# A change to a kernel

A Trainium2 kernel in Tile. Each change is traced through the code before it is run; then its result is given, and at the end why.

## The inputs

From the reference program:

~~~python
D_MODEL = 1024
BATCH = 1
SEQ = 256
DEPTH = 2
N_A = DEPTH // 2
N_B = DEPTH - N_A
N_META = 16
POOL_WINDOWS = (2, 4, 8, 16)
N_POOL_GROUPS = len(POOL_WINDOWS)
POOL_GROUP_DIM = D_MODEL // N_POOL_GROUPS
MAX_WINDOW = max(POOL_WINDOWS)
N_HEADS = 8
QK_NOPE_DIM = 128
QK_ROPE_DIM = 64
V_HEAD_DIM = 128
Q_LORA_RANK = 384
KV_LORA_RANK = 256
ROPE_THETA = 10000.0
ATTN_SCALE = (QK_NOPE_DIM + QK_ROPE_DIM) ** -0.5
Q_BLOCK = 128
N_EXPERT_GROUPS = 4
EXPERTS_PER_GROUP = 8
N_EXPERTS = N_EXPERT_GROUPS * EXPERTS_PER_GROUP
TOP_K_IN_GROUP = 2
D_EXPERT = 256
MOE_GROUP_ROWS = 256
RMS_EPS = 1e-6
NEG_INF = -1e30
D_FF = 2816
NORM_EPS = 1e-6
NSA_HEADS = 8
NSA_KV_HEADS = 2
NSA_GROUP = NSA_HEADS // NSA_KV_HEADS
NSA_HEAD_DIM = 64
CMP_BLOCK = 32
CMP_STRIDE = 16
SEL_BLOCK = 64
SEL_TOPK = 16
WINDOW = 512
FORCE_SCORE = 1e4
SSD_HEADS = 16
SSD_HEAD_DIM = 64
SSD_D_INNER = SSD_HEADS * SSD_HEAD_DIM
SSD_GROUPS = 2
SSD_STATE = 128
SSD_CONV = 4
SSD_CHUNK = 128
SSD_NORM_EPS = 1e-5
def setup_inputs(seed=0):
    out = dict(first_inputs(seed))
    for name, value in second_inputs(seed + 1).items():
        if name != "x":
            out[name + "_2"] = value
    return out
def setup_inputs(seed=0):
    import zlib
    import numpy as np
    out = dict(_drawn_inputs(seed))
    spreads = {}
    factors = {'b_q_norm': 3.362,
     'router_g_bias': 3.202,
     'a_cmp_pe_k_2': 191.128,
     'a_cmp_pe_v_2': 8.0,
     'c_w1_2': 8.0,
     'c_w2_2': 8.0,
     'c_ln_b_2': 5.739,
     'c_k_k_2': 7.438}
    for name, (base, spread) in spreads.items():
        noise = np.random.default_rng([zlib.crc32(name.encode()), seed]).standard_normal(out[name].shape)
        drawn = base * np.exp(spread * noise) if base else spread * noise
        out[name] = __import__('jax').numpy.asarray(drawn.astype(out[name].dtype))
    for name, factor in factors.items():
        out[name] = (out[name] * factor).astype(out[name].dtype)
    return out
~~~

## The kernel

This version passes the check below. Parts that the changes do not touch are left out, as marked.

~~~python
import math
from contextlib import ExitStack, contextmanager
import numpy as np
import concourse.bass as bass
import concourse.tile as tile
from concourse import mybir
F32 = mybir.dt.float32
R32 = mybir.dt.float32r
BF16 = mybir.dt.bfloat16
I32 = mybir.dt.int32
AF = mybir.ActivationFunctionType
OP = mybir.AluOpType
AX = mybir.AxisListType
PSUM = bass.MemoryType.PSUM
P = 128
D = 1024
S = 256
NM = 16
L = S + NM
KD = D // P
NE = 32
CAP = 32
NG = NE // 4
NF = 22
NEG = -1e30
def blocks(w):
# ... lines 27 to 32 stand in the diff
        out.append(np.ascontiguousarray(b[i:i + 16].transpose(1, 0, 2)).reshape(-1))
    return np.concatenate(out)
def pad_cols(w, n):
    return np.concatenate([w, np.zeros((w.shape[0], n - w.shape[1]), w.dtype)], 1)
def cols(v):
    v = np.asarray(v).reshape(-1)
    return v.reshape(-1, P).T
VECS1 = [("a_norm", 8), ("a_scale", 8), ("kv_norm", 8), ("kv_lat", 2), ("b_norm", 8), ("q_norm", 3),
         ("ffn0", 8), ("ffn1", 8)]
TAB = [("ident", 128), ("pcol", 8)]
# ... lines 43 to 49 stand in the diff
XT = 8
WINDOWS = (2, 4, 8, 16)
def offsets(spec):
    out, o = {}, 0
    for n, k in spec:
# ... lines 55 to 57 left out
def tables():
    i = np.arange(P)
    inv = 10000.0 ** (-np.arange(0, 64, 2, dtype=np.float32) / np.float32(64))
    ang = np.arange(L, dtype=np.float32)[:, None] * inv.astype(np.float32)[None, :]
# ... lines 62 to 66 left out
    t = {
        "ident": np.eye(P),
        "mask": np.where(np.arange(L)[None, :] - 144 <= i[:, None], 0.0, NEG),
# ... lines 70 to 74 left out
    t["cmask"] = ok.reshape(P, 32)
    t["cadd"] = np.where(ok, 0.0, NEG).reshape(P, 32)
    t["upto"] = i[:, None] <= i[None, :]
    t["after"] = i[:, None] > i[None, :]
    same = (i[:, None] // 64) == (i[None, :] // 64)
# ... lines 80 to 85 left out
    return {name: np.concatenate([t[n].astype(np.float32) for n, _ in tab], 1)
            for name, tab in (("tab", TAB), ("taba", TABA), ("tabm", TABM), ("tabr", TABR))}
def bands():
    s, t = np.arange(L)[:, None], np.arange(L)[None, :]
    out = []
    for o, n, m in ((0, P, 144), (P, P, 144), (2 * P, 16, 16)):
# ... lines 92 to 94 left out
        out.append(pad_rows(b.reshape(n, -1), P))
    out.append((np.arange(P)[:, None] < np.arange(P)[None, :]).astype(np.float32))
    return np.ascontiguousarray(np.concatenate(out, 1))
def fm(a):
    n, d = a.shape
    return np.ascontiguousarray(a.T.reshape(d // P, P, n).transpose(1, 0, 2))
def pack1(a):
# ... lines 102 to 105 left out
    v = [a["a_norm"][0], a["a_scale"][0], a["kv_norm"], a["kv_lat_norm"], a["b_norm"][0], a["b_q_norm"][0],
# ... lines 107 to 110 left out
    o["a_w"] = np.ascontiguousarray(a["a_w"][0].reshape(4, 2, P, 256).transpose(2, 0, 1, 3)).reshape(-1)
    r = np.concatenate([a["router_g"], a["router_e"]], 2)
    o["wr"] = np.ascontiguousarray(r.reshape(2, KD, P, 36).transpose(2, 0, 1, 3))
    o["br"] = np.concatenate([a["router_g_bias"], a["router_e_bias"]], 1)
    gu = np.concatenate([a["w_gate"], a["w_up"]], 3).reshape(2, NG, 4, 2, 4, P, 512)
# ... lines 116 to 125 stand in the diff
        o[f"w_o{g}"] = blocks(a["b_w_o"][0][512 * g:512 * g + 512])
    return o
VECS2 = [("final", 8)] + [(f"n{l}{i}", 8) for l in range(2) for i in range(6)] + [
    ("conv", 48), ("convb", 12), ("dskip", 8), ("ssdn", 8), ("mu", 48), ("w0", 8), ("a0", 8), ("kk", 8), ("ka", 8),
    ("rk", 8), ("lnb", 8)]
def ffn_gu(g, u):
    K, M = g.shape
    b = np.stack([w.reshape(K // P, P, M // P, P).transpose(2, 0, 1, 3) for w in (g, u)], 1)
    return tiles(b.reshape(-1, P, P))
def rows_major(w):
    K, M = w.shape
    return np.ascontiguousarray(w.reshape(-1, 2048 // M, P, M).transpose(0, 2, 1, 3)).reshape(-1)
def pad_rows(w, n):
    return np.concatenate([w, np.zeros((n - w.shape[0], w.shape[1]), w.dtype)], 0)
def pack2(a):
    o = {}
    for l in range(2):
        for f in (1, 2):
            o[f"gu{l}{f}"] = ffn_gu(a[f"ffn{f}_w_gate_2"][l], a[f"ffn{f}_w_up_2"][l])
            o[f"dn{l}{f}"] = blocks(a[f"ffn{f}_w_down_2"][l])
# ... lines 146 to 151 left out
    gd = pad_cols(np.concatenate([pad_cols(w[:, 1280:z0], 32), w[:, d0:]], 1), P)
# ... lines 153 to 155 left out
    o["w_in"] = blocks(np.concatenate([gd] + xz + [kv[0], kv[2], kv[4], kv[1], kv[3], kv[5], w[:, hq]], 1))
    wo = a["ab_w_out_2"][0]
    o["w_outs"] = blocks(wo[512:])
    o["w_outa"] = blocks(wo[hq])
    o["pw1"] = np.ascontiguousarray(np.stack([a[f"a_cmp_w1_{n}_2"][0].reshape(16, P, 64).transpose(1, 0, 2)
                                              for n in "kv"], 1)).reshape(-1)
    o["pw2"] = np.ascontiguousarray(np.stack([a[f"a_cmp_w2_{n}_2"][0] for n in "kv"], 1))
    o["ppe"] = np.ascontiguousarray(np.stack([a[f"a_cmp_pe_{n}_2"][0].reshape(16, P).T for n in "kv"], 1))
# ... lines 164 to 173 left out
    o["cw_k"] = blocks(a["c_w_k_2"][0])
    o["cw_r"] = rows_major(a["c_w_r_2"][0])
    o["cw_v"] = np.ascontiguousarray(a["c_w_v_2"][0].reshape(KD, P, 4, S).transpose(2, 1, 0, 3)).reshape(-1)
    wo = a["c_w_o_2"][0]
    o["cw_o0"], o["cw_o1"] = blocks(wo[:512]), blocks(wo[512:])
    o["cwa1"] = rows_major(np.concatenate([pad_cols(a[f"c_{n}1_2"][0], 128) for n in "wa"], 1))
    o["cg1"] = rows_major(pad_cols(a["c_g1_2"][0], 256))
    o["cwa2"] = np.concatenate([pad_rows(a[f"c_{n}2_2"][0], 128) for n in "wa"], 1).reshape(-1)
    o["cg2"] = blocks(pad_rows(a["c_g2_2"][0], 256))
# ... lines 183 to 185 left out
def setup(tc, st, I):
    c = Ctx()
    c.tc, c.nc, c.I = tc, tc.nc, I
    nc = c.nc
    c.cst = st.enter_context(tc.tile_pool(name="cst", bufs=1))
    c.ps = st.enter_context(tc.tile_pool(name="ps", bufs=1, space=PSUM))
# ... lines 192 to 195 left out
    c.eps6 = c.cst.tile([P, 1], F32, name="eps6")
    nc.vector.memset(c.eps6, 1e-6)
    c.t = {}
    c.places, c.place = [], 0
    c.halves, c.half = [], 0
# ... lines 201 to 209 left out
def wtile(c):
    c.place += 1
    p, tag = c.places[c.place % len(c.places)]
    return p.tile([P, 2048], F32, tag=tag, name="w")
def table(c, pool, name, spec):
    c.t.update(vecs(c, name, spec, pool))
def vecs(c, name, spec, pool):
    off, n = offsets(spec)
    t = pool.tile([P, n], F32, name=name)
    c.nc.sync.dma_start(t, c.I[name])
    return {k: t[:, o:o + w] for k, (o, w) in off.items()}
def bank(c):
    c.n += 1
    c.turn += 1
    i = c.rot[c.turn % len(c.rot)]
    return c.ps.tile([P, 512], F32, tag=f"ps{i}", name=f"p{c.n}")
@contextmanager
def kept(c, n):
    rot, out = c.rot, []
    for i in rot[-n:]:
# ... lines 230 to 232 left out
        out.append(f)
# ... lines 234 to 236 left out
def weave(source, most):
    live, now, n = [], 0.0, 0
    while True:
        while len(live) < most:
            g = source()
            if g is None:
                break
            live.append([now, n, g])
# ... lines 245 to 250 left out
        if y is None:
# ... lines 252 to 255 left out
def wload(c, name, i, n=2048):
    t = wtile(c)
    a = c.I[name]
    c.nc.sync.dma_start(t[:, :n], bass.AP(tensor=a.tensor, offset=a.offset + i * P * 2048, ap=[[n, P], [1, n]]))
    return t
@contextmanager
def halves(c, n):
    with c.tc.tile_pool(name=f"hl{c.n}", bufs=1, side="right") as p:
        old = c.halves
        c.halves = old + [(p, len(old) + i) for i in range(n)]
        yield
        c.halves = old
def split(c, w, o, n=1024, place=None):
    if place is None:
        c.half += 1
        place = c.half
    p, i = c.halves[place % len(c.halves)]
    h = p.tile([P, 1024], R32, tag=f"wh{i}", name="wh")
    l = p.tile([P, 1024], R32, tag=f"wl{i}", name="wl")
    c.last = [c.nc.scalar.activation(h[:, :n], w[:, o:o + n], AF.Copy),
              c.nc.vector.tensor_tensor(l[:, :n], w[:, o:o + n], h[:, :n], op=OP.subtract)]
    return h, l
def mm3(c, out, wh, wl, ah, al, start, stop):
    mm = c.nc.tensor.matmul
    mm(out, wh, ah, start=start, stop=False, skip_group_check=True)
# ... lines 281 to 288 stand in the diff
    def part(self, i, place=None):
        if i not in self.p:
            if i and i - 1 not in self.p:
                self.part(i - 1)
            if i % 2 == 0:
                self.w = wload(self.c, self.name, i // 2, min(16, self.nb - 8 * i) * P)
            if self.free and place is None:
                n, more = -(-self.nb // 8), len(self.c.halves) - self.free
                if i >= n - more:
                    place = self.free + i - (n - more)
                elif i >= n - more - self.free:
                    place = i - (n - more - self.free)
            with ExitStack() as st:
                for b in self.behind:
                    st.enter_context(self.c.tc.issue_after(b.ins))
                self.p[i] = split(self.c, self.w, i % 2 * 1024, min(8, self.nb - 8 * i) * P, place)
            self.behind = self.c.last
        return self.p[i]
    def ahead(self, n):
        c, old = self.c, self.c.places
        c.places = old[:BASE]
        for i in range(n):
# ... lines 311 to 330 stand in the diff
    for m in range(M):
        p = bank(c)
        with ExitStack() as st:
            if then and m == M - 1:
                d.part((M * K - 1) // 8)
                then.ahead(AHEAD)
                for i in c.last:
                    st.enter_context(c.tc.issue_after(i.ins))
            d.col(m, p[:, :N], src)
            evac(m, p[:, :N])
        if late and m:
            late(m - 1)
        if fill:
            fill(m)
    if late:
        late(M - 1)
def toks(N):
    return [(t, t * P, min(P, N - t * P)) for t in range(-(-N // P))]
def rows_rstd(c, pool, xs, n, out):
    nc = c.nc
    s = pool.tile([P, 2], F32, name="ss", bufs=3)
    for i, x in enumerate(xs):
        junk = pool.tile([P, 1024], F32, name="junk")
        nc.scalar.activation(junk[:n, :x.shape[-1]], x, AF.Square, accum_out=s[:n, i:i + 1])
    if len(xs) > 1:
        nc.vector.tensor_tensor(s[:n, :1], s[:n, :1], s[:n, 1:], op=OP.add)
    nc.scalar.activation(out, s[:n, :1], AF.Sqrt, bias=c.eps6[:n], scale=1.0 / D)
    nc.vector.reciprocal(out, out)
def spread(c, pool, p, tk, dim, eps):
    nc = c.nc
    col = pool.tile([P, len(tk)], F32, name="col", bufs=2)
    for n in sorted({n for _, _, n in tk}):
        t = [i for i, _, w in tk if w == n]
# ... lines 364 to 370 left out
def rstd(c, pool, x, K, N, dim, eps, name="rs"):
    nc = c.nc
    tk = toks(N)
    p = bank(c)
    for k in range(K):
        sq = pool.tile([P, N], F32, name="sq" + name, bufs=2)
        nc.scalar.activation(sq, x(k), AF.Square)
        for t, o, n in tk:
            nc.tensor.matmul(p[:n, t:t + 1], sq[:, o:o + n], c.ones[:, :1], start=k == 0 and t == 0,
                             stop=k == K - 1, skip_group_check=True)
    r = pool.tile([P, N], F32, name=name)
    nc.scalar.activation(r, spread(c, pool, p, tk, dim, eps)[:, :N], AF.Copy)
    return r
class Squares:
    def __init__(self, c, pool, K, name="sum"):
        self.c, self.pool, self.K, self.name, self.k = c, pool, K, name, 0
# ... lines 387 to 409 stand in the diff
def parts(c, h, l, x, scale=None):
    nc = c.nc
    if scale is None:
        nc.scalar.activation(h, x, AF.Copy)
        nc.vector.tensor_tensor(l, x, h, op=OP.subtract)
    else:
        nc.scalar.activation(h, x, AF.Copy, scale=scale)
        nc.vector.scalar_tensor_tensor(l, x, scale, h, op0=OP.mult, op1=OP.subtract)
def pool_mixer(c, x, v):
    nc, tc = c.nc, c.tc
    tk = toks(L)
    with ExitStack() as st:
        st.enter_context(halves(c, 2))
        p = st.enter_context(tc.tile_pool(name="pm", bufs=1))
        w = wload(c, "a_w", 0)
        xt = p.tile([P, 3, D], F32, name="xt")
        for t, o, n in tk:
            nc.sync.dma_start(xt[:n, t], c.I["h0t"][o:o + n])
        band = p.tile([P, 4 * 304 + P], F32, name="band")
        nc.sync.dma_start(band, c.I["band"])
        nc.gpsimd.tensor_copy(c.bef, band[:, 4 * 304:])
        c.late()
        xh = p.tile([P, KD, L], R32, name="xh")
        xl = p.tile([P, KD, L], R32, name="xl")
        for k in range(KD):
            parts(c, xh[:, k], xl[:, k], x[:, k], v["a_norm"][:, k:k + 1])
        wp = [split(c, w, o) for o in (0, 1024)]
# ... lines 437 to 439 left out
        z = p.tile([P, 3, D], F32, name="z", bufs=2)
        for u in range(2):
            for t, o, n in tk:
                q = bank(c)
                for j in range(2):
                    g = 2 * u + j
                    for k in range(2):
                        a = slice(j * 512 + k * 256, j * 512 + k * 256 + 256)
                        mm3(c, q[:n, j * 256:j * 256 + 256], xh[:, 2 * g + k, o:o + n], xl[:, 2 * g + k, o:o + n],
# ... lines 449 to 453 left out
        for m in range(KD):
            q = bank(c)
            for t, o, n in tk:
                r = min(144, L - o)
                b = t * 576 + m // 2 * r
                nc.tensor.matmul(q[:, o:o + r], z[:n, t, m * P:m * P + P], band[:n, b:b + r], start=t == 0, stop=t == 2,
                                 skip_group_check=True)
            nc.vector.scalar_tensor_tensor(x[:, m], q[:, :L], v["a_scale"][:, m:m + 1], x[:, m], op0=OP.mult,
                                           op1=OP.add)
def first_of(c, p, out, cand, T, n):
# ... lines 464 to 468 left out
    nc.vector.tensor_reduce(m, k, axis=AX.X, op=OP.min)
    nc.vector.tensor_tensor(out, k, m[:, :, None].to_broadcast([P, T, n]), op=OP.is_equal)
def slots(c, q, tok, sl, rank, E1, E2):
    nc = c.nc
    T = len(tok)
    u = q.tile([P, T, NE], F32, name="su")
    w = q.tile([P, 2, T, NE], F32, name="sw")
    io = c.slot[:, None, :NE].to_broadcast([P, T, NE])
    nc.vector.tensor_scalar(u, rank, float(CAP), 16384.0, op0=OP.is_ge, op1=OP.mult)
    nc.vector.tensor_tensor(u, u, rank, op=OP.add)
    nc.vector.scalar_tensor_tensor(u, io, float(CAP), u, op0=OP.mult, op1=OP.add)
# ... lines 480 to 486 stand in the diff
    with ExitStack() as st:
        st.enter_context(ring(c, MORE[layer]))
        p = st.enter_context(tc.tile_pool(name="moe", bufs=1))
        br = c.br[:, layer]
        hh = p.tile([P, T, D], R32, name="hh")
        hl = p.tile([P, T, D], R32, name="hlo")
        rows = p.tile([P, 4, N], F32, name="rows")
# ... lines 494 to 498 left out
        with ExitStack() as s2:
            q = s2.enter_context(tc.tile_pool(name="route", bufs=1))
# ... lines 501 to 503 left out
            xt = q.tile([P, T, D], F32, name="xt")
# ... lines 505 to 507 left out
            for h in range(2):
# ... lines 509 to 512 left out
                for k in range(4 * h, 4 * h + 4):
                    for t, o, n in tok:
                        nc.tensor.matmul(pl[:n, t * 36:t * 36 + 36], x[:, k, o:o + n], c.wr[:, k],
                                         start=k == 0 and t == 0, stop=k == KD - 1, skip_group_check=True)
# ... lines 517 to 530 left out
            nc.vector.tensor_reduce(gm, g, axis=AX.X, op=OP.max)
# ... lines 532 to 544 left out
            for i, E in enumerate((E1, E2)):
                m = q.tile([P, T], F32, name=f"m{i}")
                nc.vector.tensor_reduce(m, em, axis=AX.X, op=OP.max)
# ... lines 548 to 551 left out
                mx.append(m)
# ... lines 553 to 576 left out
        def experts(lp):
            G = 256
            for gg in range(NG // 2):
                if gg:
                    nc.vector.tensor_scalar(sl[:, :2], sl[:, :2], -float(G), None, op0=OP.add)
                Sm = lp.tile([P, T, G], R32, name="Sm", bufs=2)
# ... lines 583 to 589 left out
                for k in range(KD):
                    xT.append(lp.tile([P, G], F32, name="xT", bufs=XT))
                    pg = bank(c)
                    for t, o, n in tok:
                        for i, hx in enumerate((hh, hl)):
                            nc.tensor.matmul(pg[:, :G], hx[:n, t, k * P:k * P + P], Sm[:n, t],
                                             start=t == 0 and i == 0, stop=t == T - 1 and i == 1)
                    gk = gain[:, k:k + 1]
# ... lines 598 to 603 left out
                for g in (2 * gg, 2 * gg + 1):
                    so = g % 2 * P
                    po = bank(c)
                    for hf in range(2):
                        ws = [moe_tile(c, layer, g, hf * 4 + j) for j in range(4)]
# ... lines 609 to 621 left out
                    ws = [moe_tile(c, layer, g, 8 + j) for j in range(4)]
                    y = [lp.tile([P, 512], F32, name="y", bufs=3) for _ in range(2)]
                    for nh in range(2):
                        py = bank(c)
                        for f in range(2):
                            for j in range(4):
                                nc.tensor.matmul(py[32 * j:32 * j + 32], hT[:, f, 32 * j:32 * j + 32],
                                                 ws[j][:, f * D + nh * 512:f * D + nh * 512 + 512], start=f == 0,
# ... lines 630 to 634 left out
                    sc = lp.tile([P, N], F32, name="sc", bufs=2)
                    s1 = lp.tile([P, N], F32, name="sc1")
                    pc = c.t["pcol"][:, g:g + 1]
                    for i, o in enumerate((s1, sc)):
                        nc.vector.scalar_tensor_tensor(o, rows[:, i], pc, rows[:, 2 + i], op0=OP.is_equal, op1=OP.mult)
                    nc.vector.tensor_tensor(sc, sc, s1, op=OP.add)
                    for k in range(KD):
                        pz = bank(c)
                        nc.tensor.matmul(pz[:, :N], y[k // 4][:, k % 4 * P:k % 4 * P + P], sc, start=True, stop=True)
                        nc.vector.tensor_tensor(x[:, k], x[:, k], pz[:, :N], op=OP.add)
# ... lines 645 to 647 left out
        for t, o, n in tok:
            nc.tensor.matmul(pcn[:, :NE], c.onb[:n], Eb[:n, t], start=t == 0, stop=t == T - 1)
        nc.vector.tensor_reduce(cnt[:, 0, :1], pcn[:, :NE], axis=AX.X, op=OP.max)
        nc.vector.tensor_scalar(cnt[:, 1, :8], c.slot[:, 1:9], float(CAP), cnt[:, 0, :1], op0=OP.mult, op1=OP.is_lt)
        nc.vector.tensor_reduce(cnt[:, 0, 1:2], cnt[:, 1, :8], axis=AX.X, op=OP.add)
# ... lines 653 to 658 stand in the diff
                beyond = lp.tile([P, T, NE], F32, name="beyond")
                nc.vector.tensor_scalar(rank, rank, -float(CAP), None, op0=OP.add)
                nc.vector.tensor_scalar(beyond, rank, 0.0, 65536.0, op0=OP.is_lt, op1=OP.mult)
                nc.vector.tensor_tensor(rank, rank, beyond, op=OP.add)
                slots(c, lp, tok, sl, rank, E1, E2)
            with tc.tile_pool(name="exq", bufs=1) as lp:
                experts(lp)
def moe_tile(c, layer, g, j):
    t = wtile(c)
    c.nc.sync.dma_start(t, c.I["moe"][layer, g, j])
    return t
def rope(c, p, out, raw, N, o, rows=P, name="rp"):
    nc = c.nc
    pr = bank(c)
    nc.tensor.matmul(pr[:rows, :N], c.t["rot"][:rows, :rows], raw[:rows], start=True, stop=True)
    t = p.tile([P, N], F32, name=name)
    nc.vector.tensor_tensor(t[:rows], pr[:rows, :N], c.t["sin"][:rows, o:o + N], op=OP.mult)
    nc.vector.tensor_tensor(out, raw[:rows], c.t["cos"][:rows, o:o + N], op=OP.mult)
    nc.vector.tensor_tensor(out, out, t[:rows], op=OP.add)
def softmax(c, p, s, ps, n, mask, scale):
    nc = c.nc
    nc.vector.scalar_tensor_tensor(s[:, :n], ps, scale, mask, op0=OP.mult, op1=OP.add)
    m = p.tile([P, 2], F32, name="smx", bufs=4)
    nc.vector.tensor_reduce(m[:, :1], s[:, :n], axis=AX.X, op=OP.max, negate=True)
# ... lines 683 to 694 stand in the diff
        kn = p.tile([P, H, L], F32, name="kn")
        kr = p.tile([P, L], F32, name="kr")
        vt = p.tile([P, 3, D], F32, name="vt")
        qr = p.tile([P, 4, S], F32, name="qr")
# ... lines 699 to 724 stand in the diff
            for k in range(2):
# ... lines 726 to 733 stand in the diff
                                               op1=OP.mult)
                parts(c, qh[:, k], ql[:, k], cq[:, k])
            dense(c, "w_uk", 2, H, L, lambda k: (lh[:, k], ll[:, k]),
                  lambda m, ps: nc.scalar.activation(kn[:, m], ps, AF.Copy))
            wf = wload(c, "w_uv", 0)
            hl = [split(c, wf, k * D) for k in range(2)]
            for t, o, n in toks(L):
                for nh in range(2):
                    pv = bank(c)
                    a = slice(nh * 512, nh * 512 + 512)
                    for k in range(2):
# ... lines 745 to 747 left out
                        else:
                            nc.tensor.matmul(pv[:n], lat[:, k, o:o + n], wf[:, k * D + nh * 512:k * D + nh * 512 + 512],
                                             start=k == 0, stop=k == 1)
                    nc.scalar.activation(vt[:n, t, nh * 512:nh * 512 + 512], pv[:n], AF.Copy)
        with tc.tile_pool(name="att", bufs=1) as q:
            oh = q.tile([P, H, S], R32, name="oh")
            ol = q.tile([P, H, S], R32, name="ol")
            qn = q.tile([P, H, S], F32, name="qn")
            have = {"q": 0, "o": 0}
            def queries():
                uq = Dense(c, "w_uq", 3, 12)
                src = lambda k: (qh[:, k], ql[:, k])
                late = None
                for m in range(12):
                    ps = bank(c)
                    uq.col(m, ps[:, :S], src)
# ... lines 764 to 766 left out
                    if m < 4:
                        t = q.tile([P, S], F32, name="qrr", bufs=2)
                        nc.scalar.activation(t, ps[:, :S], AF.Copy)
                        late = lambda m=m, t=t: rope(c, q, qr[:, m], t, S, NM, name="qrp")
# ... lines 771 to 774 left out
            def out(g):
                d = Dense(c, f"w_o{g}", 4, KD)
                for m in range(KD):
                    ps = bank(c)[:, :S]
                    d.col(m, ps, lambda k: (oh[:, 4 * g + k], ol[:, 4 * g + k]))
                    nc.vector.tensor_tensor(x[:, m, NM:], x[:, m, NM:], ps, op=OP.add)
                    yield 1.3, 0
            def head(hd):
# ... lines 783 to 786 left out
                for b in range(2):
                    n = NM + P + b * P
# ... lines 789 to 791 left out
                    nc.tensor.matmul(ps[:, :n], qr[rh, hd // 2, qs], kr[rh, :n], start=False, stop=True)
                    s = q.tile([P, L], F32, name="s", bufs=6)
                    softmax(c, q, s, ps[:, :n], n, c.t["mask"][:, L - n:], scale)
                    sc.append(s)
# ... lines 796 to 798 left out
                for b in range(2):
                    n = NM + P + b * P
# ... lines 801 to 807 left out
                    nc.vector.tensor_copy(pT[:NM, full, qs], pt[:NM, full * P:full * P + P])
# ... lines 809 to 813 left out
                nc.tensor.matmul(po[:, :P], vt[:NM, 1, vs], pT[:NM, 1, :P], start=False, stop=False)
                nc.tensor.matmul(po[:, P:S], vt[:, 1, vs], pT[:, 1, P:], start=False, stop=False)
                nc.tensor.matmul(po[:, P:S], vt[:NM, 2, vs], pT[:NM, 2, P:], start=False, stop=True)
                parts(c, oh[:, hd], ol[:, hd], po[:, :S])
# ... lines 818 to 829 left out
class Final:
    def __init__(self, c, x, gain):
        self.c, self.x, self.gain, self.stack = c, x, gain, ExitStack()
        p = self.stack.enter_context(c.tc.tile_pool(name="fin", bufs=1, side="right"))
        self.r = rstd(c, p, lambda k: x[:, k], KD, S, D, c.eps6)
    def chunk(self, k):
        pin(self.c, self.c.nc.vector.scalar_tensor_tensor(self.x[:, k], self.x[:, k], self.gain[:, k:k + 1], self.r,
# ... lines 837 to 839 left out
def router(c, layer, gain):
    c.nc.sync.dma_start(c.wr, c.I["wr"][:, layer])
    c.nc.gpsimd.tensor_tensor(c.wr, c.wr, gain[:, :, None].to_broadcast([P, KD, 36]), op=OP.mult)
def block1(c, upto=9):
    nc = c.nc
    with ExitStack() as st:
        st.enter_context(ring(c, 12 - BASE))
        p = st.enter_context(c.tc.tile_pool(name="b1", bufs=1))
        x = c.cst.tile([P, KD, L], F32, name="x")
        v = vecs(c, "vec1", VECS1, p)
        for k in range(0, KD, 2):
            nc.sync.dma_start(x[:, k:k + 2], c.I["h0"][:, k:k + 2])
# ... lines 852 to 856 left out
        c.slot = p.tile([P, 256], F32, name="slot")
        nc.gpsimd.iota(c.slot, pattern=[[1, 256]], base=0, channel_multiplier=0, allow_small_or_imprecise_dtypes=True)
        def late():
            table(c, c.cst, "tab", TAB)
            c.ident = c.t["ident"]
            router(c, 0, v["ffn0"])
            b = c.I["br"]
# ... lines 864 to 873 stand in the diff
def second(c, st):
    p = st.enter_context(c.tc.tile_pool(name="b2", bufs=1))
    v = vecs(c, "vec2", VECS2, p)
    st.enter_context(halves(c, AHEAD))
    return v
class Normed:
    def __init__(self, c, x, gain, coef):
        self.c, self.x, self.stack, self.r = c, x, ExitStack(), None
        nc = c.nc
        self.p = p = self.stack.enter_context(c.tc.tile_pool(name=f"nrm{c.n}", bufs=1, side="right"))
        self.g = p.tile([P, KD], F32, name="pg")
        nc.vector.tensor_scalar(self.g, gain, coef, None, op0=OP.mult)
        self.h = p.tile([P, KD, S], F32, name="h")
        self.sq = Squares(c, p, KD)
    def add(self, m, ps):
        nc = self.c.nc
        self.sq.add(ps)
        nc.vector.tensor_scalar(self.h[:, m], ps, self.g[:, m:m + 1], None, op0=OP.mult)
        if m == KD - 2:
            s = self.p.tile([P, 1], F32, name="pre")
            pin(self.c, nc.scalar.activation(s, self.c.eps6, AF.Sqrt))
    def chunk(self, k):
        nc, p, x = self.c.nc, self.p, self.x
        if self.r is None:
            self.r = self.sq.done(p)
# ... lines 899 to 903 left out
class Normal:
    def __init__(self, c, p, x, gain, prev, d):
        self.c, self.p, self.x = c, p, x
        self.h = p.tile([P, KD, S], R32, name="xh")
        self.l = p.tile([P, KD, S], R32, name="xl")
        self.sq = Squares(c, p, KD, "xs")
        low = None
        for k in range(KD):
            a = prev.chunk(k)
            g = gain[:, k:k + 1]
            h, l = self.h[:, k], self.l[:, k]
            i = pin(c, c.nc.scalar.activation(h, x[:, k], AF.Copy, scale=g))
            if low:
                j = low()
                if k == BEHIND:
                    d.behind = [i, j]
            low = lambda h=h, l=l, k=k, g=g: pin(c, c.nc.vector.scalar_tensor_tensor(l, x[:, k], g, h, op0=OP.mult,
                                                                                  op1=OP.subtract))
        low()
        with ExitStack() as st:
            for n in (a, i):
                if n is not None:
                    st.enter_context(c.tc.issue_after(n.ins))
            for k in range(KD):
                self.sq.add(x[:, k])
        prev.close()
    def __call__(self, k):
        return self.h[:, k], self.l[:, k]
    def rstd(self):
        r = self.p.tile([P, S], F32, name="rx")
        self.c.nc.scalar.activation(r, self.sq.done(self.p)[:, :S], AF.Copy)
        return r
def ffn(c, x, prev, d, wdn, gpre, gpost, then=None):
    nc, tc = c.nc, c.tc
    with ExitStack() as st:
        st.enter_context(ring(c, 6 - BASE))
        p = st.enter_context(tc.tile_pool(name="ffn", bufs=1))
        ah = p.tile([P, NF, S], R32, name="ah")
        al = p.tile([P, NF, S], R32, name="al")
        q = st.enter_context(tc.tile_pool(name="ffx", bufs=1))
        src = Normal(c, q, x, gpre, prev, d)
# ... lines 945 to 968 left out
def silu_half(c, p, out, xh, shape, name="th"):
    t = p.tile(shape, F32, name=name, bufs=2)
    c.nc.scalar.activation(t, xh, AF.Tanh)
    c.nc.vector.scalar_tensor_tensor(out, t, 1.0, xh, op0=OP.add, op1=OP.mult)
# ... lines 973 to 975 left out
def nsa_ssd(c, x, prev, v, d, then=None):
    nc, tc = c.nc, c.tc
    with ExitStack() as st:
# ... lines 979 to 996 left out
        with ExitStack() as s1:
            q = s1.enter_context(tc.tile_pool(name="win", bufs=1))
            src = Normal(c, q, x, v["n02"], prev, d)
# ... lines 1000 to 1002 left out
            w2 = q.tile([P, 2, 64], F32, name="w2")
# ... lines 1004 to 1013 left out
            def ev(kind, j, ps):
                r = R[0]
                if kind == "x":
                    xb = q.tile([P, 3 + S], F32, name="xb", bufs=2)
                    nc.gpsimd.memset(xb[:, :3], 0.0)
                    nc.vector.tensor_tensor(xb[:, 3:], ps, r, op=OP.mult)
                    y = q.tile([P, S], F32, name="cy", bufs=3)
                    nc.scalar.activation(y, xb[:, 3:], AF.Identity, scale=cw[:, 36 + j:37 + j], bias=cw[:, 48 + j:49 + j])
                    for u in range(3):
                        nc.vector.scalar_tensor_tensor(y, xb[:, u:u + S], cw[:, 12 * u + j:12 * u + j + 1], y,
                                                       op0=OP.mult, op1=OP.add)
                    silu_half(c, q, xc[:, j], y, [P, S])
                elif kind == "z":
                    y = q.tile([P, S], F32, name="cy", bufs=3)
                    nc.vector.scalar_tensor_tensor(y, ps, 0.5, r, op0=OP.mult, op1=OP.mult)
                    silu_half(c, q, zs[:, j], y, [P, S])
                else:
                    t = q.tile([P, S], F32, name="raw", bufs=3)
                    nc.vector.tensor_tensor(t, ps, r, op=OP.mult)
                    if kind == "gd":
                        return lambda: tokens(t, 48, gdt)
                    if kind == "q" or kind == "k" and j:
                        return lambda: rope(c, q, qf[:, j] if kind == "q" else kf[:, j - 1], t, S, 0)
                    if kind == "k":
                        kcv[0] = q.tile([P, S], F32, name="kc")
                        return lambda: rope(c, q, kcv[0], t, S, 0)
                    if j:
                        return lambda: tokens(t, P, vt[:, :, j - 1])
                    kcv[1] = q.tile([P, S], F32, name="vc")
                    nc.gpsimd.tensor_copy(kcv[1], t)
            def cols(a, b):
                late = None
                n = 0
                for m in range(a, b):
                    if m == 0:
                        two, one = bank(c), bank(c)
                        outs = [two[:, :S], two[:, S:], one[:, :S]]
# ... lines 1051 to 1114 left out
        with ExitStack() as s1:
# ... lines 1116 to 1118 left out
            part = q.tile([P, KD, S], F32, name="part")
# ... lines 1120 to 1127 left out
            def ev(m, ps):
                nc.vector.tensor_tensor(part[:, m], part[:, m], ps, op=OP.add)
                h.add(m, part[:, m])
            dense(c, "w_outa", 4, KD, S, lambda k: (mh[:, k], ml[:, k]), ev, then=then)
    return h
def nsa(c, q, qf, kf, vt, gdt, kcm, vcm, oh, ol):
# ... lines 1134 to 1223 left out
    def first():
        yield from compressed(0)
        yield from compressed(1)
        yield from heads(0)
        yield from heads(2)
# ... lines 1229 to 1237 left out
    nc.scalar.dma_start(rowv, bass.AP(tensor=d.tensor, offset=d.offset, ap=[[0, P], [16, 2], [1, 16]]))
# ... lines 1239 to 1257 left out
        nc.tensor.matmul(pc[:, k * H:k * H + H], c.t["upto"], da[:, k], start=True, stop=True)
# ... lines 1259 to 1261 left out
    nc.tensor.matmul(pc[:, :H], c.t["after"], da[:, 0], start=True, stop=True)
# ... lines 1263 to 1300 left out
                    nc.tensor.matmul(pr[:, j * P:j * P + P], da[:, k, h:h + 1].to_broadcast([P, P]), c.t["upto"],
                                     start=True, stop=True)
# ... lines 1303 to 1347 left out
def rwkv(c, x, prev, v, d, then=None):
    nc, tc = c.nc, c.tc
    NP = KD
    with ExitStack() as st:
        p = st.enter_context(tc.tile_pool(name="rw", bufs=1))
        KR = p.tile([P, NP, 4, 2, 64], F32, name="KR")
# ... lines 1354 to 1362 left out
        T = p.tile([P, 32, 32], F32, name="T32")
        def xs():
            return [[p.tile([P, S], R32, name="xs", tag=f"xs{i}", bufs=NP) for i in range(2)] for _ in range(NP)]
        table(c, p, "tabr", TABR)
        ps = bank(c)
# ... lines 1368 to 1381 left out
        with tc.tile_pool(name="rec", bufs=3) as q:
            part = rwkv_rec(c, p, q, v, xv, hg, KR, bb, kt, Vt, gg, bon, dc, inv, T, o, result)
        h = Normed(c, x, v["n13"], 1.0)
        def ev(m, ps):
            nc.vector.tensor_tensor(part[m], part[m], ps, op=OP.add)
            h.add(m, part[m])
# ... lines 1388 to 1390 left out
def rwkv_in(c, p, q, x, r, v, d, KR, bb, kt, ld, dc, inv, T, xs):
    nc = c.nc
    NP = KD
    four = lambda t: t.rearrange("p (c n) -> p c n", c=4)
    half = [slice(0, 64), slice(64, 128)]
# ... lines 1396 to 1402 left out
    nc.scalar.dma_start(w0, bass.AP(tensor=w0d.tensor, offset=w0d.offset, ap=[[0, P], [1, D]]))
# ... lines 1404 to 1426 left out
    sq = {}
    rn = q.tile([P, 2, NP, 2], F32, name="rn")
    with kept(c, 3) as keep:
        stat, low, lowg = [f() for f in keep]
        def ev(m, ps):
            nc.scalar.activation(kt[m], ps, AF.Copy)
            nc.scalar.activation(KR[:, m, :, 0], four(ps), AF.Copy, scale=v["kk"][:, m:m + 1])
            sq[m] = temp("ksq")
            nc.scalar.activation(sq[m], ps, AF.Square, scale=v["kk"][:, m:m + 1])
# ... lines 1436 to 1444 left out
        outs = [b2[:, :S], b2[:, S:], b1[:, :S]]
# ... lines 1446 to 1484 left out
        ps = bank(c)[:, :S]
        nc.tensor.matmul(ps, w2[:, D + m * P:D + m * P + P], ha, start=True, stop=True)
        t, r = temp("th"), temp("ka")
        nc.scalar.activation(t, ps, AF.Tanh, scale=0.5, bias=sc[:, m:m + 1])
# ... lines 1489 to 1514 left out
    at = inv[:, 0]
# ... lines 1516 to 1527 left out
    with kept(c, 4) as keep:
        pr = [f() for f in keep]
        outs = [pr[m // 2][:, m % 2 * S:m % 2 * S + S] for m in range(NP)]
# ... lines 1531 to 1572 left out
def rwkv_rec(c, p, q, v, xv, hg, KR, bb, kt, Vt, gg, bon, dc, inv, T, outs, result):
    nc = c.nc
    NP, NC = KD, 4
    four = lambda t: t.rearrange("p (c n) -> p c n", c=NC)
    half = [slice(0, 64), slice(64, 128)]
# ... lines 1578 to 1587 left out
    w2 = None
    part = []
    def values(i, t, wait):
        ps = room()
        ts = slice(t * P, t * P + P)
        for k in range(KD):
            a, b = d.part(2 * i + k // 4)
# ... lines 1595 to 1598 left out
        for u, s in enumerate(half):
            for g in range(2):
                nc.scalar.activation(Vt[half[1 - g], 2 * i:2 * i + 2, 2 * t + u],
                                     ps[s].rearrange("p (m g i) -> p g m i", m=2, g=2)[:, g], AF.Copy)
        have["v"] += t
    def bonus(n):
        ps = bank(c)
# ... lines 1606 to 1612 left out
        for u, s in enumerate(half):
            for g in range(2):
                nc.vector.tensor_copy(
                    bon[half[1 - g], 4 * n:4 * n + 4].rearrange("p m (t u) -> p u t m", u=2)[:, u],
                    ps[s, :16].rearrange("p (t m g) -> p g t m", t=2, m=4)[:, g])
    def gate(m):
        ps = room()
# ... lines 1620 to 1622 left out
    def outer(m, wait):
        ps = room()
        for k in range(4):
            mm3(c, ps, *e.block(m, k), *outs[k], k == 0, k == 3)
            if k % 2:
                yield 0.65, wait
        part.append(p.tile([P, S], F32, name="part", tag="xs0", bufs=NP))
        nc.scalar.activation(part[m], ps, AF.Copy)
    e = Dense(c, "cw_o0", 4, KD)
    def fill():
# ... lines 1633 to 1639 left out
        w2 = wload(c, "cg2", 0)
# ... lines 1641 to 1647 left out
        while not all(k in outs for k in range(4)):
# ... lines 1649 to 1652 left out
    def pair(m):
        while 2 * have["v"] <= m:
            yield 0, 0.5
        bk = q.tile([P, NC, 2, 64], F32, name="bk")
        W1 = q.tile([P, NC, 2, 2, 64], F32, name="W1")
        X = q.tile([P, NC, 2, 64], F32, name="X")
        for h, s, o in heads:
            nc.scalar.activation(bk[s, :, h], four(bb[m][s]), AF.Copy)
# ... lines 1661 to 1667 stand in the diff
            pg = bank(c)
            for j in range(NC):
                nc.tensor.matmul(pg[:, j * P:j * P + P], bk[s, j].rearrange("p i n -> p (i n)"),
                                 KR[s, m, j].rearrange("p e n -> p (e n)"), start=True, stop=True)
            pg = pg.rearrange("p (j e t) -> p j e t", j=NC, e=2)
            nc.vector.tensor_tensor(G[s], pg[s], sub(0)[s], op=OP.mult)
            last[:] = [nc.vector.tensor_tensor(W1[o, :, h], pg[o], sub(1)[o], op=OP.mult)]
# ... lines 1675 to 1686 left out
        for i in (1, 0):
            t = q.tile([P, NC, 2, 32], F32, name=f"D{i}", bufs=2)
            nc.gpsimd.tensor_tensor(t, inv[:, i, :, 4 * m:4 * m + 4].rearrange("p t c -> p c t")[:, :, None].to_broadcast([P, NC, 2, 32]),
                                    c.t["uind"][:, None, :, None].to_broadcast([P, NC, 2, 32]), op=OP.mult)
            D2.append(t.rearrange("p c u t -> p c (u t)"))
# ... lines 1692 to 1707 left out
        py = banks[m % 3]()
        SD = None
        for j in range(NC):
            pr = bank(c)
            for h, s, o in heads:
                nc.tensor.matmul(pr[s, :64], W1[:, j, h, 0], X[:, j, h], start=True, stop=True)
                nc.tensor.matmul(py[o, 64 * j:64 * j + 64], W1[:, j, h, 1], X[:, j, h], start=j == 0, stop=False,
                                 skip_group_check=True)
# ... lines 1716 to 1721 left out
            nc.vector.tensor_copy(X[half[0], j, 0], pu[half[0], :64])
            nc.scalar.activation(X[half[1], j, 1], pu[half[1], :64], AF.Copy)
            yield 0.2, 0.8
            if j < NC - 1:
                pz = bank(c)
                for h, s, o in heads:
                    nc.tensor.matmul(pz[s, :64], BK[:, h, j], X[:, j, h], start=True, stop=True)
                new = q.tile([P, 64], F32, name="SD")
                for h, s, o in heads:
                    ST = X[s, j + 1, h]
# ... lines 1732 to 1738 left out
            for h, s, o in heads:
                nc.tensor.matmul(py[o, 64 * j:64 * j + 64], G[s, j, 1], X[s, j, h], start=False, stop=True,
                                 skip_group_check=True)
# ... lines 1742 to 1778 left out
        py = yield from pair(m)
        now["pairs"] -= 1
        done.append(norm(m, py))
    last = []
# ... lines 1783 to 1847 left out
~~~

## The check

Each version is built for the chip and then run in the instruction-level simulator with its race detector on. The run must end, and the outputs must be finite and agree with the reference within bounds. A version can fail by a data race, a semaphore race, a deadlock, NaN or inf, wrong values, a read of memory that it has not written, or a refusal by the build. The simulator fills memory that was never written with NaN and refuses most reads of bytes that still belong to an earlier tile. Tile gives a tile its slot at its first write; tiles of one tag take their slots in the order in which the code first writes them, while other ready work may be reordered; a deadlock over slots is found when the kernel is built.

## Change 1, to the kernel above

~~~diff
--- before.py
+++ after.py
@@ -27,6 +27,9 @@
     K, M = w.shape
     b = w.reshape(K // P, P, M // P, P).transpose(2, 0, 1, 3).reshape(-1, P, P)
     return tiles(b)
+def row_blocks(w):
+    K, M = w.shape
+    return tiles(w.reshape(K // P, P, M // P, P).transpose(0, 2, 1, 3).reshape(-1, P, P))
 def tiles(b):
     out = []
     for i in range(0, len(b), 16):
@@ -43,7 +46,7 @@
 TABA = [("mask", L), ("cos", L), ("sin", L), ("rot", 128)]
 TABM = [("cmask", 32), ("cadd", 32), ("upto", 128), ("after", 128)]
 TABR = [("gm", 256), ("gq", 256), ("uind", 2), ("hind", 2)]
-MORE = (5, 6)
+MORE = (4, 6)
 AHEAD = 3
 BASE = 4
 BEHIND = 5
@@ -116,10 +119,10 @@
     gu = gu.transpose(0, 1, 3, 2, 5, 4, 6).reshape(2, NG, 8, P, 2048)
     dn = a["w_down"].reshape(2, NG, 4, 2, P, D).transpose(0, 1, 2, 4, 3, 5).reshape(2, NG, 4, P, 2048)
     o["moe"] = np.concatenate([gu, dn], 2)
-    o["w_dkv"] = blocks(pad_cols(a["w_dkv"], 384))
+    o["w_dkv"] = row_blocks(pad_cols(a["w_dkv"], 384))
     o["w_uk"] = blocks(a["w_uk"].reshape(256, 1024))
     o["w_uv"] = np.ascontiguousarray(a["w_uv"].reshape(2, P, 1024).transpose(1, 0, 2)).reshape(-1)
-    o["w_dq"] = blocks(a["b_w_dq"][0])
+    o["w_dq"] = row_blocks(a["b_w_dq"][0])
     uq = a["b_w_uq"][0]
     o["w_uq"] = blocks(np.concatenate([uq[:, :, P:].reshape(384, 512), uq[:, :, :P].reshape(384, 1024)], 1))
     for g in range(2):
@@ -281,8 +284,9 @@
     mm(out, wh, al, start=False, stop=False, skip_group_check=True)
     mm(out, wl, ah, start=False, stop=stop, skip_group_check=True)
 class Dense:
-    def __init__(self, c, name, K, M, free=None):
+    def __init__(self, c, name, K, M, free=None, rows=False):
         self.c, self.name, self.K, self.nb, self.free = c, name, K, K * M, free
+        self.rows = rows and M
         self.w = None
         self.p = {}
         self.behind = []
@@ -311,20 +315,20 @@
             self.part(i, i)
         c.places = old
     def block(self, m, k):
-        b = m * self.K + k
+        b = k * self.rows + m if self.rows else m * self.K + k
         h, l = self.part(b // 8)
         o = b % 8 * P
         return h[:, o:o + P], l[:, o:o + P]
     def col(self, m, out, src):
         for k in range(self.K):
             mm3(self.c, out, *self.block(m, k), *src(k), k == 0, k == self.K - 1)
-    def first(self, outs, src):
+    def first(self, outs, src, two=2):
         mm = self.c.nc.tensor.matmul
         for k in range(self.K):
             h, l = src(k)
             for i in range(3):
                 for m, out in enumerate(outs):
-                    mm(out, self.block(m, k)[i == 1], l if i == 2 else h, start=k == 0 and i == 0 and m % 2 == 0,
+                    mm(out, self.block(m, k)[i == 1], l if i == 2 else h, start=k == 0 and i == 0 and m % two == 0,
                        stop=k == self.K - 1 and i == 2, skip_group_check=True)
 def dense(c, name, K, M, N, src, evac, late=None, fill=None, then=None):
     d = Dense(c, name, K, M, then and AHEAD)
@@ -387,23 +391,23 @@
     def add(self, x):
         c, nc = self.c, self.c.nc
         self.k += 1
-        if self.k in (1, self.K):
-            sq = self.pool.tile([P, S], F32, name=f"{self.name}{self.k}")
-            if self.k == 1:
-                self.acc = sq
+        if self.k == 1:
+            sq = self.pool.tile([P, S], F32, name=f"{self.name}1")
+            self.sums = [sq]
         else:
-            sq = self.pool.tile([P, S], F32, name=self.name, bufs=2)
+            sq = self.pool.tile([P, S], F32, name=self.name, bufs=3)
         nc.scalar.activation(sq, x, AF.Square)
-        if 1 < self.k < self.K:
-            nc.gpsimd.tensor_tensor(self.acc, self.acc, sq, op=OP.add)
-        self.last = sq
+        if 1 < self.k < self.K - 1:
+            nc.gpsimd.tensor_tensor(self.sums[0], self.sums[0], sq, op=OP.add)
+        elif self.k > 1:
+            self.sums.append(sq)
     def done(self, pool):
         c, nc = self.c, self.c.nc
         p = bank(c)
-        for i, sq in enumerate((self.acc, self.last)):
+        for i, sq in enumerate(self.sums):
             for t in range(2):
                 nc.tensor.matmul(p[:, t:t + 1], sq[:, t * P:t * P + P], c.ones[:, :1], start=i == 0 and t == 0,
-                                 stop=i == 1, skip_group_check=True)
+                                 stop=i == 2, skip_group_check=True)
         return spread(c, pool, p, toks(S), D, c.eps6)
 def pin(c, i):
     return c.tc.keep_in_program_order(i)
@@ -480,7 +484,7 @@
     for i, E in enumerate((E1, E2)):
         nc.vector.tensor_tensor(w[:, i], u, E, op=OP.mult)
     nc.vector.tensor_reduce(sl[:, :2], w, axis=AX.X, op=OP.add)
-def moe(c, x, N, layer, gain):
+def moe(c, x, N, layer, gain, then=None):
     nc, tc = c.nc, c.tc
     tok = toks(N)
     T = len(tok)
@@ -653,6 +657,8 @@
         nc.vector.tensor_copy(nr, cnt[:, 0, 1:2])
         with tc.tile_pool(name="exp", bufs=1) as lp:
             experts(lp)
+        if then:
+            then()
         more = nc.values_load(nr[:1, :1], min_val=0, max_val=8)
         with tc.For_i(0, more, 1):
             with tc.tile_pool(name="exs", bufs=1) as lp:
@@ -683,12 +689,12 @@
     nc.scalar.activation(s[:, :n], s[:, :n], AF.Exp, bias=m[:, :1], accum_out=m[:, 1:2])
     nc.vector.reciprocal(m[:, 1:2], m[:, 1:2])
     nc.gpsimd.tensor_scalar(s[:, :n], s[:, :n], m[:, 1:2], None, op0=OP.mult)
-def mla(c, x, v):
+def mla(c, x, v, d):
     nc, tc = c.nc, c.tc
     H = 8
     scale = 192.0 ** -0.5
     with ExitStack() as st:
-        st.enter_context(halves(c, 2))
+        st.enter_context(halves(c, 1))
         p = st.enter_context(tc.tile_pool(name="mla", bufs=1))
         table(c, p, "taba", TABA)
         router(c, 1, v["ffn1"])
@@ -699,26 +705,24 @@
         qh = p.tile([P, 3, S], R32, name="qh")
         ql = p.tile([P, 3, S], R32, name="ql")
         with tc.tile_pool(name="proj", bufs=1) as q:
-            xh = q.tile([P, KD, L], R32, tag="xh", name="xh")
-            xl = q.tile([P, KD, L], R32, tag="xl", name="xl")
-            for k in range(KD):
-                parts(c, xh[:, k], xl[:, k], x[:, k], v["kv_norm"][:, k:k + 1])
-            r = rstd(c, q, lambda k: x[:, k], KD, L, D, c.eps6)
+            def two(x, gain, n):
+                out = []
+                for k in range(KD):
+                    out.append([q.tile([P, L], R32, name=i, bufs=KD)[:, :n] for i in ("xh", "xl")])
+                    parts(c, *out[k], x[:, k], gain[:, k:k + 1])
+                return out
             lat = q.tile([P, 2, L], F32, name="lat")
             cq = q.tile([P, 3, S], F32, name="cq")
-            def ev(m, ps):
-                if m < 2:
-                    nc.vector.tensor_tensor(lat[:, m], ps, r, op=OP.mult)
-                else:
-                    t = q.tile([P, L], F32, name="krr")
-                    nc.vector.tensor_tensor(t[:64], ps[:64], r[:64], op=OP.mult)
-                    rope(c, q, kr[:64], t, L, 0, 64, name="krp")
-                    nc.scalar.dma_start(kr[64:], kr[:64])
-            dense(c, "w_dkv", KD, 3, L, lambda k: (xh[:, k], xl[:, k]), ev)
-            yh = q.tile([P, KD, L], R32, tag="xh", name="yh")
-            yl = q.tile([P, KD, L], R32, tag="xl", name="yl")
-            for k in range(KD):
-                parts(c, yh[:, k, :S], yl[:, k, :S], x[:, k, NM:], v["b_norm"][:, k:k + 1])
+            xs = two(x, v["kv_norm"], L)
+            c.half = 0
+            ps = [bank(c)[:, :L] for _ in range(3)]
+            d.first(ps, lambda k: xs[k], 1)
+            r = rstd(c, q, lambda k: x[:, k], KD, L, D, c.eps6)
+            ys = two(x[:, :, NM:], v["b_norm"], S)
+            for m in range(2):
+                nc.vector.tensor_tensor(lat[:, m], ps[m], r, op=OP.mult)
+            t = q.tile([P, L], F32, name="krr")
+            nc.vector.tensor_tensor(t[:64], ps[2][:64], r[:64], op=OP.mult)
             r2 = rstd(c, q, lambda k: lat[:, k], 2, L, 256, c.eps6, name="r2")
             lh = q.tile([P, 2, L], R32, name="lh")
             ll = q.tile([P, 2, L], R32, name="ll")
@@ -726,8 +730,14 @@
                 nc.vector.scalar_tensor_tensor(lat[:, k], lat[:, k], v["kv_lat"][:, k:k + 1], r2, op0=OP.mult,
                                                op1=OP.mult)
                 parts(c, lh[:, k], ll[:, k], lat[:, k])
-            dense(c, "w_dq", KD, 3, S, lambda k: (yh[:, k, :S], yl[:, k, :S]),
-                  lambda m, ps: nc.vector.tensor_tensor(cq[:, m], ps, r[:, NM:], op=OP.mult))
+            d = Dense(c, "w_dq", KD, 3, rows=True)
+            b = bank(c)
+            ps = [b[:, :S], b[:, S:], bank(c)[:, :S]]
+            d.first(ps, lambda k: ys[k])
+            rope(c, q, kr[:64], t, L, 0, 64, name="krp")
+            nc.scalar.dma_start(kr[64:], kr[:64])
+            for m in range(3):
+                nc.vector.tensor_tensor(cq[:, m], ps[m], r[:, NM:], op=OP.mult)
             r3 = rstd(c, q, lambda k: cq[:, k], 3, S, 384, c.eps6, name="r3")
             for k in range(3):
                 nc.vector.scalar_tensor_tensor(cq[:, k], cq[:, k], v["q_norm"][:, k:k + 1], r3, op0=OP.mult,
@@ -864,10 +874,12 @@
             nc.sync.dma_start(c.br, bass.AP(tensor=b.tensor, offset=b.offset, ap=[[0, P], [36, 2], [1, 36]]))
         c.late = late
         pool_mixer(c, x, v)
-        if upto > 1:
-            moe(c, x, L, 0, v["ffn0"])
-        if upto > 2:
-            mla(c, x, v)
+        with halves(c, 1):
+            d = Dense(c, "w_dkv", KD, 3, rows=True)
+            if upto > 1:
+                moe(c, x, L, 0, v["ffn0"], lambda: d.part(0, 0))
+            if upto > 2:
+                mla(c, x, v, d)
         if upto > 3:
             moe(c, x[:, :, NM:], S, 1, v["ffn1"])
     return x
@@ -1661,7 +1673,7 @@
             nc.vector.tensor_copy(bk[s, :, 1 - h], four(kt[m][s]))
             nc.vector.tensor_copy(X[o, :, h], Vt[o, m])
             nc.scalar.activation(W1[s, :, h], KR[s, m], AF.Copy)
-            nc.gpsimd.memset(X[s, 0, h], 0.0)
+            nc.vector.memset(X[s, 0, h], 0.0)
         yield 0, 1.5
         G = q.tile([P, NC, 2, 64], F32, name="G")
         for h, s, o in heads:
~~~

### Trace

1. The diff, hunk by hunk.
 - `row_blocks` packs 128x128 blocks k-major; `w_dkv` and `w_dq` use it.
 - `MORE` goes (5, 6) to (4, 6): one fewer 8 KiB weight slot in the first `moe`.
 - `Dense` gets `rows`; `block` indexes `k * self.rows + m`; `first` gets `two`.
 - `Squares` keeps a list `sums` of three tiles; tag `sum` gets bufs=3, and tile `sum{K}` goes.
 - `moe` gets `then`, called between the static experts and the `For_i`.
 - `mla` takes `d`, opens `halves(c, 1)`, uses per-k tiles `xh`/`xl`, and runs `first` over three banks, then over two.
 - `block1` opens an outer `halves(c, 1)`, builds `d`, and passes `lambda: d.part(0, 0)`.
 - One memset of `X[s, 0, h]` moves from gpsimd to vector.

2. Packing. `w_dkv` is 1024x384, reshaped to (8,128,3,128) and transposed to (8,3,128,128), so block index is 3k+m. `block` uses b = 3k+m, since `rows and M` is 3. First b=0, middle k=4, m=1 gives 13, last k=7, m=2 gives 23. `nb` is 24, so there are three parts of 8. `part(0)` loads 16 blocks (2048 columns), `part(2)` loads min(16, 24-16)=8 blocks. Host packing and reads agree.

3. Accumulation flags. With `two=1`, `m % 1 == 0` holds for every m, so each of the three separate banks gets start at k=0, i=0. Each has 272 fp32 columns of 512. For `w_dq`, outputs 0 and 1 share bank `b`: m=0 starts, m=1 does not. The Trainium skill states that a first matmul clears the bits of the whole bank, and a later group finding clear bits overwrites. So m=1 overwrites its own columns, and m=2 starts its own bank. This closes.

4. `Squares` with K=8. k=1 makes `sums[0]`; k=2 to 6 are added to it, since 1 < k < 7; k=7 and k=8 are appended. Three entries, and `stop=i == 2` matches the last. The two appended tiles hold two of three slots of tag `sum`, and no seventh rotation comes after k=8. Total tiles stay at four (1+1+2 before, 1+3 now). This closes.

5. Half slots in `mla`. `c.halves` has the outer place 0 and the inner place 1. `part(0, 0)` uses place 0. After `c.half = 0`, part 1 gets place 1 and part 2 gets 2 % 2 = 0. At k=2, b is 6, 7, 8, so parts 0 and 1 are both live, in different places. At k=5, b is 15, 16, 17: part 2 replaces part 0, last used at b=7. For `w_dq`, places are 1, 0, 1, each predecessor finished. The half tiles close.

6. The raw weight tile behind those halves. In `part`, `if i % 2 == 0: self.w = wload(...)` loads on even i only. So `d.part(0, 0)` loads one [P, 2048] tile and splits columns 0 to 1023. Part 1 later runs `split(self.c, self.w, i % 2 * 1024, ...)` with i=1, reading columns 1024 to 2047 of that same tile. When is part 1 first asked for? At b=8 in `d.first`, inside `mla`, after `moe` has returned. So the tile's last accessors are the scalar Copy and the vector subtract in `mla`.

7. Does anything claim that slot in between? `then()` precedes `with tc.For_i(0, more, 1)`, whose body calls `experts(lp)`. That loops gg over 4 and two g each, with per group 2 x 4 + 4 = 12 `moe_tile` calls, hence 96 `wtile` calls. Each does `c.place += 1` and takes `c.places[c.place % len(c.places)]`, with the same tags.

8. Numbers. The body of `ring` is left out. If `BASE` is 4, `block1` adds 12-4=8 and `moe` adds `MORE[0]`=4, there are 16 places. With the printed `wload` of `a_w` as the only earlier one, place is 1, then 97 after the static experts, and the `w_dkv` load takes 98, slot 98 % 16 = 2, a base slot. The loop takes 99 to 194; 114, 130, 146, 162, 178 and 194 also map to slot 2. The exact slot does not matter: 96 consecutive turns cover any ring of this size several times.

9. Is the earlier tile free at turn 114? A tile is released only after all its accessors, and two of them stand after the loop, in `mla`. The write of turn 114 into that tag is inside the loop body. It waits for a release that depends on the part-1 split. The split cannot move ahead of the loop: its output tile sits in the inner halves pool opened in `mla`, which lies partly on the bytes of the loop's `exq` pool and so waits for that pool's users. The loop must finish first, and it needs the slot. That is a cycle.

10. Does a runtime trip count of zero avoid it? The body is traced and scheduled once whatever `more` is, so the slot demand is there at build. Does a pool with several buffers per tag avoid it? The pool's creation line is left out; `places` lists each slot as its own (pool, tag) pair, which points to one buffer per tag. A slot in the moe ring would be no better, as the loop body's 96 turns cycle through its tags too.

11. Did the earlier version hold a tile this way? It built both `Dense` objects inside `mla`, so parts 0 and 1 shared a load with no loop between. Elsewhere `ahead` fetches several parts together, with no `For_i` visible between.

12. Remaining `mla` changes. `xh`/`xl` have bufs=8 and `ys` reuses them after the `d.first` matmuls, program-ordered. `kr[64:]` is still copied from `kr[:64]` after `rope`. `ps` is read into `lat` and `t` before the `w_dq` banks are taken. Space: one weight slot (8 KiB) goes, one half pair (8 KiB) comes, so `moe` is level. The vector memset writes `X[s, 0, h]` in SBUF, legal, and tracked by Tile.

13. Weighing. Arithmetic, banks and half slots hold. The one fault met, and on every schedule, is the `w_dkv` weight tile that stays live across a `For_i` whose body reclaims its slot. The forecast is that the build finds the slot deadlock. A read of a replaced tile would be the alternative form if releases came earlier, but the release follows all accessors.

Verdict before the run: it deadlocks (chance of passing: 8 in 100).

### Result

The version deadlocked.

~~~text
DeadlockException: Deadlock detected!
Tile w_2033 (needed by I-1777, BassTileLoopBlock from kernel.py::663) is waiting for a slot of tag 'w2' of pool 'ring0' (bufs=1); all of that tag's slots are held by w_1757.
If the tiles on a line above must be live at the same time, raise bufs= for their tag or give some of them another tag.
  line 1853, in kernel: with tile.TileContext(nc) as tc:
~~~

## Trying a fix

Steps 6 to 9 found this: `w_1757` is the `w_dkv` load of `d.part(0, 0)`, kept by part 1's split after the loop, and `w_2033` in loop block I-1777 needs its slot, tag 'w2' of 'ring0'. The early load must end before the loop; part 1 loads afresh, needing no extra space.

~~~diff
--- before.py
+++ after.py
@@ -295,6 +295,6 @@
             if i and i - 1 not in self.p:
                 self.part(i - 1)
-            if i % 2 == 0:
-                self.w = wload(self.c, self.name, i // 2, min(16, self.nb - 8 * i) * P)
+            if i % 2 == 0 or self.w is None:
+                self.w = wload(self.c, self.name, i // 2, min(16, self.nb - i // 2 * 16) * P)
             if self.free and place is None:
                 n, more = -(-self.nb // 8), len(self.c.halves) - self.free
@@ -309,4 +309,7 @@
             self.behind = self.c.last
         return self.p[i]
+    def early(self):
+        self.part(0, 0)
+        self.w, self.behind = None, []
     def ahead(self, n):
         c, old = self.c, self.c.places
@@ -878,5 +881,5 @@
             d = Dense(c, "w_dkv", KD, 3, rows=True)
             if upto > 1:
-                moe(c, x, L, 0, v["ffn0"], lambda: d.part(0, 0))
+                moe(c, x, L, 0, v["ffn0"], d.early)
             if upto > 2:
                 mla(c, x, v, d)
~~~

The early raw tile now has only the two split instructions of part 0 as readers, both before the loop, so its slot is released in time. Part 1 reloads 16 blocks, 2048 columns, and reads the second half. No pool grows. Only the half pair stays live over the loop, in a pool the loop never claims. Left-out bank counts and the reordered `mla` could still hide a second fault, but the trace's arithmetic there holds. Chance of passing: 84 in 100.

The patched version passed the check.

The run confirms that the loop gets its slot and that no second fault follows; the patched version was not run on a chip. The patch cures the fault for the check. It keeps the early split but fetches the first 16 blocks twice, half unread each time. "Only the half pair stays live over the loop" is false: `x` does too. Clearing `behind` was not tested alone.

## Why change 1 failed

The deciding rule is Tile's, and the build's message bears it out: a slot is freed after all accessors of its tile, and a loop body's demand for slots is met at build, whatever the trip count. Before the change `mla` built its own `w_dkv` `Dense` after `moe` had returned, so no loop stood between the load and the split of its upper half.

On a chip. The build stops while the instructions are being ordered, so no program exists and nothing reaches a chip.

The trace in hindsight. The forecast was right. Steps 6 to 9 decided it. Steps 8 and 10 rested on left-out ring and pool lines: 98 % 16 = 2 agrees with the tag in the message, and bufs=1 settles step 10's inference about the pool. The message also settles step 13's doubt: the outcome was a slot wait, not a read of a replaced tile. The patched version passed, so the remaining `mla` changes, which step 12 traced, hid no second fault that the check finds.

To carry over. When a weight load is hoisted ahead of a Tile loop, list every later reader of the raw tile, and check that none stands after a loop whose body needs the slot which that tile holds; where every tag has one buffer, a body that cycles through the same tags does.
